# A change to a kernel

A Trainium2 kernel in Tile. Each change is traced through the code before it is run; then its result is given, and at the end why.

## The inputs

From the reference program:

~~~python
D_MODEL = 2048
BATCH = 1
SEQ = 256
DEPTH = 2
N_MIXERS = 2
N_MLA_LAYERS = (DEPTH + 1) // 2
N_GDN_LAYERS = DEPTH // 2
RMS_EPS = 1e-6
MLA_HEADS = 16
MLA_Q_RANK = 512
MLA_KV_RANK = 512
MLA_NOPE_DIM = 128
MLA_ROPE_DIM = 64
MLA_V_DIM = 128
MLA_QK_DIM = MLA_NOPE_DIM + MLA_ROPE_DIM
MLA_IN_DIM = MLA_Q_RANK + MLA_KV_RANK + MLA_ROPE_DIM
ROPE_THETA = 10000.0
Q_BLOCK = 128
GDN_QK_HEADS = 16
GDN_V_HEADS = 32
GDN_HEAD_DIM_K = 128
GDN_HEAD_DIM_V = 128
GDN_KEY_DIM = GDN_QK_HEADS * GDN_HEAD_DIM_K
GDN_VALUE_DIM = GDN_V_HEADS * GDN_HEAD_DIM_V
GDN_CONV_DIM = 2 * GDN_KEY_DIM + GDN_VALUE_DIM
GDN_IN_DIM = GDN_CONV_DIM + GDN_VALUE_DIM + 2 * GDN_V_HEADS
GDN_CONV = 4
GDN_CHUNK = 64
D_FF = 5632
FFN_CONV = 3
kernel_name = "hybrid_mla_gdn_convffn"
_drawn_inputs = setup_inputs
def setup_inputs(seed: int = 0) -> dict:
    key = jax.random.key(seed)
    ks = iter(jax.random.split(key, 32))
    def nrm(shape, scale):
        return jax.random.normal(next(ks), shape, jnp.float32) * scale
    def gain(shape):
        return 1.0 + nrm(shape, 0.02)
    D = D_MODEL
    x = jax.random.normal(next(ks), (BATCH, SEQ, D), jnp.float32)
    offs = jax.random.randint(next(ks), (BATCH, 1), 0, 1024, dtype=jnp.int32)
    positions = (jnp.arange(SEQ, dtype=jnp.int32)[None, :] + offs).astype(jnp.int32)
    nm, ng = N_MLA_LAYERS, N_GDN_LAYERS
    A = jax.random.uniform(next(ks), (ng, GDN_V_HEADS), jnp.float32, 1.0, 16.0)
    dt = jnp.exp(jax.random.uniform(next(ks), (ng, GDN_V_HEADS), jnp.float32,
                                    math.log(1e-3), math.log(0.1)))
    return {
        "x": x,
        "positions": positions,
        "mla_norm": gain((nm, D)),
        "mla_w_in": nrm((nm, D, MLA_IN_DIM), D ** -0.5),
        "mla_q_norm": gain((nm, MLA_Q_RANK)),
        "mla_kv_norm": gain((nm, MLA_KV_RANK)),
        "mla_w_uq": nrm((nm, MLA_Q_RANK, MLA_HEADS * MLA_QK_DIM), MLA_Q_RANK ** -0.5),
        "mla_w_ukv": nrm((nm, MLA_KV_RANK, MLA_HEADS * (MLA_NOPE_DIM + MLA_V_DIM)), MLA_KV_RANK ** -0.5),
        "mla_w_o": nrm((nm, MLA_HEADS * MLA_V_DIM, D), (MLA_HEADS * MLA_V_DIM) ** -0.5),
        "gdn_norm": gain((ng, D)),
        "gdn_w_in": nrm((ng, D, GDN_IN_DIM), D ** -0.5),
        "gdn_conv_w": nrm((ng, GDN_CONV, GDN_CONV_DIM), GDN_CONV ** -0.5),
        "gdn_a_log": jnp.log(A),
        "gdn_dt_bias": dt + jnp.log(-jnp.expm1(-dt)),
        "gdn_out_norm": gain((ng, GDN_HEAD_DIM_V)),
        "gdn_w_o": nrm((ng, GDN_VALUE_DIM, D), GDN_VALUE_DIM ** -0.5),
        "ffn_norm": gain((DEPTH, D)),
        "ffn_w_up": nrm((DEPTH, D, 2 * D_FF), D ** -0.5),
        "ffn_conv_w": nrm((DEPTH, FFN_CONV, 2 * D_FF), FFN_CONV ** -0.5),
        "ffn_conv_b": nrm((DEPTH, 2 * D_FF), 0.01),
        "ffn_w_down": nrm((DEPTH, D_FF, D), D_FF ** -0.5),
        "final_norm": gain((D,)),
    }
def setup_inputs(seed=0):
    import zlib
    import numpy as np
    out = dict(_drawn_inputs(seed))
    spreads = {}
    factors = {'mla_norm': 6.275,
     'mla_q_norm': 8.0,
     'mla_kv_norm': 7.813,
     'gdn_norm': 3.553,
     'gdn_out_norm': 19.327,
     'ffn_conv_b': 32.911,
     'final_norm': 7.635,
     'ffn_norm': 8.0}
    for name, (base, spread) in spreads.items():
        noise = np.random.default_rng([zlib.crc32(name.encode()), seed]).standard_normal(out[name].shape)
        drawn = base * np.exp(spread * noise) if base else spread * noise
        out[name] = __import__('jax').numpy.asarray(drawn.astype(out[name].dtype))
    for name, factor in factors.items():
        out[name] = (out[name] * factor).astype(out[name].dtype)
    return out
~~~

## The kernel

This version passes the check below. Parts that the changes do not touch are left out, as marked.

~~~python
import math
import numpy as np
import concourse.bacc as _bacc
import concourse.bass as bass
import concourse.tile as tile
from concourse import mybir
from concourse.bass_utils import run_bass_kernel_spmd
F32 = mybir.dt.float32
F32R = mybir.dt.float32r
I32 = mybir.dt.int32
AF = mybir.ActivationFunctionType
ALU = mybir.AluOpType
E = mybir.EngineType
ENGINES = {E.PE, E.Activation, E.DVE, E.Pool, E.SP}
AX = mybir.AxisListType
PSUM = bass.MemoryType.PSUM
DRAM = bass.MemoryType.DRAM
P = 128
T = 256
D = 2048
KD = D // P
EPS = 1e-6
MLA_H = 16
RANK = 512
NOPE = 128
ROPE = 64
QK = NOPE + ROPE
THETA = 10000.0
QKH = 16
VH = 32
KEY = 2048
VAL = 4096
CONV_DIM = 2 * KEY + VAL
DFF = 5632
NFT = 2 * DFF // P
NEG = -3.0e38
WB = 4
ORDER = "q0 v0 q1 z0 v1 q2 z1 v2 q3 o0 z2 v3 o1 q4 z3 v4 o2 q5 z4 v5 q6 o3 z5 q7 v6 o4 z6 v7 o5 z7 o6 o7"
V_MLA = 0
V_GDN = V_MLA + 16
V_FFN = V_GDN + 16
V_FIN = V_FFN + 32
V_QN = V_FIN + 16
V_KVN = V_QN + 4
V_ON = V_KVN + 4
V_FCW = V_ON + 1
V_FCB = V_FCW + 2 * 3 * NFT
V_GCW = V_FCB + 2 * NFT
V_ALOG = V_GCW + 4 * (CONV_DIM // P)
V_DTB = V_ALOG + 1
NV = V_DTB + 1
C_ID = 0
C_TRI = 128
C_REST = 256
C_CMASK = 384
C_FREQ = 512
C_SIGN = 513
C_AB = 514
NCONST = 515
def shape_consts():
    c = np.zeros((P, NCONST), np.float32)
    i = np.arange(P)
    c[:, C_ID:C_ID + P] = np.eye(P)
    c[:, C_TRI:C_TRI + P] = i[:, None] <= i[None, :]
    c[:, C_REST:C_REST + P] = i[:, None] > i[None, :]
    c[:, C_CMASK:C_CMASK + P] = np.where(i[None, :] <= i[:, None], 0.0, NEG)
    f = THETA ** (-np.arange(0, ROPE, 2, dtype=np.float64) / ROPE)
    c[:, C_FREQ] = f.astype(np.float32)[i % 32]
    c[:, C_SIGN] = np.where((i // 32) % 2 == 0, -1.0, 1.0)
    c[:, C_AB] = np.where(i < 96, -1.0, 1.0)
    return c
def bc(ap, pos, n):
    a = ap.unsqueeze(pos)
    s = list(a.shape)
    s[pos] = n
    return a.broadcast_to(s)
class Flow:
    def __init__(self, trunk):
        self.t = trunk
        self.steps, self.tasks, self.events = [], [], set()
        self.now = 0
        self.used = {"acc": 0, "m": 0}
    def step(self, load, products, opens=False, needs=None):
        self.steps.append([load, products, opens, needs, None])
    def banks(self, n):
        while self.used["m"] + n > 4:
            yield 1
        self.used["m"] += n
    def release(self, n, of="m"):
        self.used[of] -= n
    def mark(self, *e):
        self.events.add(e)
    def until(self, *e):
        while e not in self.events:
            yield 1
    def spawn(self, gen, wait=1):
        self.tasks.append([self.now + wait, gen])
    def run_tasks(self):
        for task in list(self.tasks):
            if task[0] <= self.now:
                r = next(task[1], None)
                if r is None:
                    self.tasks.remove(task)
                else:
                    task[0] = self.now + r
# ... lines 106 to 125 left out
class Trunk:
    def __init__(self, tc, d, pools):
        self.tc, self.nc, self.d = tc, tc.nc, d
        self.cp, self.wp, self.hp, self.sp, self.acc, self.mp, self.dp = pools
        self.uid = 0
    def n(self, s):
        self.uid += 1
        return f"{s}_{self.uid}"
    def misc(self):
        return self.mp.tile([P, 512], F32, tag="m", name=self.n("m"))
    def setup(self):
        nc, cp = self.nc, self.cp
        self.const = cp.tile([P, NCONST], F32, name="const")
        self.vec = cp.tile([P, NV], F32, name="vec")
        self.h = [self.hp.tile([P, 4, T], F32, name=f"h{g}", tag=f"h{g}") for g in range(4)]
# ... lines 141 to 147 left out
        for nm, v in (("d", 1.0 / D), ("r", 1.0 / RANK)):
            t = cp.tile([P, P], F32, name=f"ones_{nm}")
# ... lines 150 to 152 left out
        for i, v in enumerate((EPS,)):
            t = cp.tile([P, 1], F32, name=f"eps{i}")
            nc.gpsimd.memset(t, v)
            self.eps[v] = t
        t = cp.tile([P, 1], F32, name="warm")
        nc.scalar.activation(t, self.eps[EPS], AF.Identity)
        self.x2 = [self.hp.tile([P, 4, 2, T], F32R, name=f"x2{g}", tag=f"x2{g}") for g in range(4)]
    def weights(self, src, shape, views=None, split=None):
        return self.split(self.load(src, shape), split or shape, views)
    def load(self, src, shape):
        raw = self.wp.tile([P] + shape, F32, tag="raw", name=self.n("raw"), bufs=5)
        for part, sv in (src if isinstance(src, list) else [(slice(None), src)]):
            self.nc.sync.dma_start(raw[:, :, part], sv)
        return raw
    def split(self, raw, shape, views=None):
        nc = self.nc
        wh = self.wp.tile([P] + shape, F32R, tag="wh", name=self.n("wh"), bufs=WB)
        wl = self.wp.tile([P] + shape, F32R, tag="wl", name=self.n("wl"), bufs=WB)
        for dst, of in views or ((lambda t: t, lambda t: t),):
            nc.scalar.activation(dst(wh), of(raw), AF.Copy)
            nc.vector.tensor_tensor(dst(wl), of(raw), dst(wh).bitcast(F32), ALU.subtract)
        return wh, wl
    def chunk(self, w, r0, c0, nk=2, cols=512, views=None):
        return self.weights(w[r0:r0 + nk * P, c0:c0 + cols].rearrange("(k p) m -> p k m", p=P), [nk, cols], views)
    def mm3(self, ps, ws, xs, start, stop):
        wh, wl = ws
        xh, xl = xs
        mm = self.nc.tensor.matmul
        mm(ps, wh, xh, start=start, stop=False, skip_group_check=True)
        mm(ps, wh, xl, start=False, stop=False, skip_group_check=True)
        mm(ps, wl, xh, start=False, stop=stop, skip_group_check=True)
    def banks(self):
        return [self.acc.tile([P, 512], F32, tag="acc", name=self.n("acc")) for _ in range(2)]
    def columns(self, ps, wt, k0, first, last, xs, nk=2):
        wh, wl = wt
        for k in range(nk):
            xh, xl = xs(k0 + k)
            for n in range(4):
                c = slice(n * P, n * P + P)
                self.mm3(ps[n // 2][:, (n % 2) * T:(n % 2) * T + T],
                         (wh[:, k, c], wl[:, k, c]), (xh, xl),
                         first and k == 0 and n % 2 == 0, last and k == nk - 1)
    def wide(self, w, r0, c0, nk, x2, ps=None, last=True):
        mm = self.nc.tensor.matmul
        first = ps is None
        if first:
            ps = [(self.acc if n % 2 else self.mp).tile([P, 512], F32, tag="acc" if n % 2 else "m",
# ... lines 200 to 211 left out
    def x_of(self, k):
        x = self.x2[k // 4][:, k % 4]
        return x[:, 0, :], x[:, 1, :]
    def group_d(self, w, c0, before=None):
        ps = self.banks()
        self.rows(ps, w, 0, c0, KD, self.x_of, before=before)
        return ps
    def rows(self, ps, w, r0, c0, nk, xs, first=True, last=True, before=None):
        for k in range(0, nk, 2):
            if before:
                before(k)
            self.columns(ps, self.chunk(w, r0 + k * P, c0), k, first and k == 0, last and k == nk - 2, xs)
    def norm_begin(self):
        self.sq = self.sp.tile([P, T], F32, tag="sqacc", name=self.n("sqacc"))
    def split_scaled(self, hi, lo, src, w0, tiles):
        nc = self.nc
        for n in tiles:
            nc.scalar.activation(hi[:, n, :], src[:, n, :], AF.Identity, scale=self.vec[:, w0 + n:w0 + n + 1])
        for n in tiles:
            nc.vector.scalar_tensor_tensor(lo[:, n, :], src[:, n, :], self.vec[:, w0 + n:w0 + n + 1],
                                           hi[:, n, :].bitcast(F32), ALU.mult, ALU.subtract)
    def sumsq(self, dst, src, first):
        nc = self.nc
        s = self.sp.tile([P, 4, T], F32, tag="sq4", name=self.n("sq4"))
        nc.gpsimd.tensor_tensor(s, src, src, ALU.mult)
        nc.gpsimd.tensor_tensor(s[:, 0:2, :], s[:, 0:2, :], s[:, 2:4, :], ALU.add)
        if first:
            nc.gpsimd.tensor_tensor(dst, s[:, 0, :], s[:, 1, :], ALU.add)
        else:
            nc.gpsimd.tensor_tensor(s[:, 0, :], s[:, 0, :], s[:, 1, :], ALU.add)
            nc.gpsimd.tensor_tensor(dst, dst, s[:, 0, :], ALU.add)
    def norm_group(self, g, w0):
        self.split_scaled(self.x2[g][:, :, 0, :], self.x2[g][:, :, 1, :], self.h[g], w0 + 4 * g, range(4))
        self.sumsq(self.sq, self.h[g], g == 0)
    def rsqrt(self, dst, sq, ones, eps):
        n = sq.free_size()
        ps = self.misc()
        self.nc.tensor.matmul(ps[:, :n], self.ones[ones], sq, start=True, stop=True)
        self.nc.scalar.activation(dst, ps[:, :n], AF.Sqrt, bias=self.eps[eps])
        self.nc.vector.reciprocal(dst, dst)
    def norm_end(self):
        if self.sq is None:
            return
        self.rstd = self.sp.tile([P, T], F32, tag="rstd", name=self.n("rstd"), bufs=2)
        self.rsqrt(self.rstd, self.sq, "d", EPS)
        self.sq = None
    def residual(self, g, ps):
        for b in range(2):
            hv = self.h[g][:, 2 * b:2 * b + 2, :]
            self.nc.vector.tensor_tensor(hv, ps[b].rearrange("p (n t) -> p n t", t=T), hv, ALU.add)
    def rope_tables(self, pool):
        nc, c = self.nc, self.const
        pi = self.sp.tile([P, T], I32, tag="ropet", name="pos_i", bufs=2)
        nc.gpsimd.dma_start(pi, self.d["positions"].broadcast_to([P, T]))
        a = self.sp.tile([P, T], F32, tag="ropes", name="ang", bufs=2)
        k = self.sp.tile([P, T], F32, tag="ropet", name="angk", bufs=2)
# ... lines 268 to 281 left out
        self.cos = pool.tile([P, T], F32, name="cos")
        self.sin = pool.tile([P, T], F32, name="sin")
# ... lines 284 to 289 left out
    def rope(self, dst, x):
        nc = self.nc
        s = self.sp.tile([P, T], F32, tag="ropes", name=self.n("ropes"), bufs=2)
        t = self.sp.tile([P, T], F32, tag="ropet", name=self.n("ropet"), bufs=2)
        for a, b in ((0, 1), (1, 0), (2, 3), (3, 2)):
            nc.scalar.activation(s[32 * a:32 * a + 32, :], x[32 * b:32 * b + 32, :], AF.Copy)
        nc.vector.tensor_tensor(t, x, self.cos, ALU.mult)
        nc.gpsimd.tensor_tensor(s, s, self.sin, ALU.mult)
        nc.gpsimd.tensor_tensor(dst, t, s, ALU.add)
    def latent(self, ps, w0, nm):
        nc = self.nc
        c = self.mla.tile([P, 4, T], F32, tag="lat", name=f"lat_{nm}")
        hi = self.mla.tile([P, 4, T], F32R, name=f"lath_{nm}")
        lo = self.mla.tile([P, 4, T], F32R, name=f"latl_{nm}")
# ... lines 304 to 306 left out
        s = self.mla.tile([P, T], F32, tag="latsq", name=self.n("latsq"))
        self.sumsq(s, c, True)
        r = self.mla.tile([P, T], F32, tag="latr", name=self.n("latr"))
# ... lines 310 to 318 left out
        ps = self.banks()
# ... lines 320 to 330 left out
        ps = self.banks()
# ... lines 332 to 347 left out
    def attention(self, b):
# ... lines 349 to 352 left out
        scale = QK ** -0.5
        mask = self.const[:, C_CMASK:C_CMASK + P]
        s0 = self.mla.tile([P, 4, P], F32, tag="s0", name=f"s0_{b}")
        s1 = self.mla.tile([P, 4, T], F32, tag="s1", name=f"s1_{b}")
        def score(dst, hh, qs, ke):
            mm(dst, qn[:, hh, qs], kn[:, hh, 0:ke], start=True, stop=False)
            mm(dst, qr[:, hh // 2, qs], kr[:, hh % 2, 0:ke], start=False, stop=True)
        ps = self.misc()
# ... lines 361 to 370 left out
        st = self.mla.tile([P, 2, 4], F32, tag="smax", name=f"smax_{b}")
        z = self.mla.tile([P, 2, 4], F32, tag="ssum", name=f"ssum_{b}")
# ... lines 373 to 380 left out
        pt = self.mla.tile([P, 4, 3, P], F32, tag="pt", name=f"pt_{b}")
        for j, src in enumerate((s0, s1[:, :, 0:P], s1[:, :, P:T])):
# ... lines 383 to 386 left out
        oh = self.mla.tile([P, 4, T], F32R, tag="oh", name=f"oh_{b}", bufs=2)
        ol = self.mla.tile([P, 4, T], F32R, tag="ol", name=f"ol_{b}", bufs=2)
# ... lines 389 to 399 left out
    def mla_out(self, b, o, final):
        for g in range(4):
            ps = self.banks()
            self.rows(ps, self.d["mla_w_o"], b * 512, g * 512, 4, o)
            self.residual(g, ps)
            if final is not None:
                self.norm_group(g, final)
    def mla_layer(self, pool):
# ... lines 408 to 410 left out
        def arrive(k):
            g, n = k // 4, k % 4
            self.load_x(g, n)
            self.split_scaled(self.x2[g][:, :, 0, :], self.x2[g][:, :, 1, :], self.h[g], V_MLA + 4 * g, range(n, n + 2))
            if n == 2:
                self.sumsq(self.sq, self.h[g], g == 0)
# ... lines 417 to 424 left out
        ps = self.misc()
# ... lines 426 to 431 left out
        krx = pool.tile([P, T], F32, name="krx")
        krr = pool.tile([P, T], F32, name="krr")
        self.kr = pool.tile([P, 2, T], F32, name="kr")
# ... lines 435 to 439 left out
        for nm, shape in (("qn", [4, T]), ("qr", [2, T]), ("kn", [4, T]), ("v", [2, 4, P])):
            setattr(self, nm, [pool.tile([P] + shape, F32, name=f"{nm}{i}") for i in range(2)])
        def heads(b):
            for pr in range(2):
                self.mla_q(b, pr)
            for pr in range(2):
                self.mla_kv(b, pr)
# ... lines 447 to 456 left out
    def ffn_conv(self, layer, ps, tile0):
        nc = self.nc
        u = self.ffn.tile([P, 4, T + 2], F32, tag="u", name=self.n("u"), bufs=2)
        self.norm_end()
        c = self.ffn.tile([P, 4, T], F32, tag="conv", name=self.n("conv"), bufs=4)
# ... lines 462 to 473 left out
    def ffn_pair(self, layer, j):
        nc = self.nc
        w = self.d["ffn_w_up"][layer]
        x2 = lambda k: self.x2[k // 4][:, k % 4]
        g = self.ffn_conv(layer, self.wide(w, 0, j * 512, KD, x2), 4 * j)
        nc.scalar.activation(g, g, AF.Silu)
        u = self.ffn_conv(layer, self.wide(w, 0, DFF + j * 512, KD, x2), DFF // P + 4 * j)
        nc.vector.tensor_tensor(u, u, g, ALU.mult)
        a = self.ffn.tile([P, 4, 2, T], F32R, tag="a", name=self.n("a"), bufs=6)
        nc.scalar.activation(a[:, :, 0, :], u, AF.Copy)
        nc.vector.tensor_tensor(a[:, :, 1, :], u, a[:, :, 0, :].bitcast(F32), ALU.subtract)
        return a
    def ffn_down(self, layer, j0, acts, final):
        w = self.d["ffn_w_down"][layer]
        n = len(acts)
        for g in range(4):
            ps = None
            for i, a in enumerate(acts):
                ps = self.wide(w, (j0 + i) * 512, g * 512, 4, lambda k: a[:, k], ps, i == n - 1)
            for i in range(4):
                for half in (0, T):
                    self.nc.vector.tensor_tensor(self.h[g][:, i, :], ps[i][:, half:half + T], self.h[g][:, i, :], ALU.add)
            if final is not None:
                final(g)
    def ffn_layer(self, layer, pool, final):
        self.ffn = pool
        self.ffn_down(layer, 0, [self.ffn_pair(layer, j) for j in range(5)], None)
        acts = [self.ffn_pair(layer, j) for j in range(5, 11)]
        self.norm_begin()
        self.ffn_down(layer, 5, acts, final)
# ... lines 504 to 507 left out
        ps = self.misc()
# ... lines 509 to 518 left out
    def gdn_gates(self, ps):
# ... lines 520 to 522 left out
        tl = lambda i: self.sp.tile([P, T], F32, tag=("ropes", "ropet")[i % 2], name=f"gate{i}", bufs=2)
# ... lines 524 to 531 left out
        al = self.g.tile([P, 1], F32, name="al")
# ... lines 533 to 549 left out
        gt = self.g.tile([P, 2, 64], F32, name="gt")
        yield from self.f.banks(1)
        ps = self.misc()
# ... lines 553 to 560 left out
        ps = self.misc()
        row = self.sp.tile([VH, T], F32, tag="ropes", name="grow", bufs=2)
# ... lines 563 to 568 left out
        for b in range(2):
            v.tensor_scalar(self.cneg[:, 2 * b, :], ps[:, b * VH:b * VH + VH], -1.0, None, ALU.mult)
            v.tensor_tensor(self.cb[:, b, :], ps[:, b * VH:b * VH + VH], gt[:, b, 0:VH], ALU.add)
        v.tensor_copy(self.cneg[:, 1, :], ps[:, 64:64 + VH])
        nc.gpsimd.dma_start(self.grow, row)
        self.f.release(1)
        self.f.mark("gates")
    def gdn_conv(self, ps, tiles, dst):
        nc = self.nc
        yield from self.f.until("rstd")
        self.u_at = (self.u_at + 1) % 2
        u = self.us[self.u_at]
        for b in range(2):
            nc.vector.tensor_tensor(u[:, 2 * b:2 * b + 2, 3:], ps[b].rearrange("p (n t) -> p n t", t=T),
                                    bc(self.rstd, 1, 2), ALU.mult)
        self.f.release(2, "acc")
        yield 1
        for n in range(4):
            w = lambda i: self.vec[:, V_GCW + i * (CONV_DIM // P) + tiles[n]:][:, 0:1]
            nc.scalar.activation(dst[:, n, :], u[:, n, 3:T + 3], AF.Identity, scale=w(3))
            for i in (2, 1, 0):
                nc.vector.scalar_tensor_tensor(dst[:, n, :], u[:, n, i:T + i], w(i), dst[:, n, :], ALU.mult, ALU.add)
            yield 1
        yield 1
        nc.scalar.activation(dst, dst, AF.Silu)
        yield 1
    def gdn_decays(self, b):
        nc = self.nc
        hs = slice(4 * b, 4 * b + 4)
        at = self.g.tile([P, 4, 3, P], F32, tag="at", name=f"at_{b}", bufs=2)
        nl = self.g.tile([P, 4, 2, P], F32, tag="nl", name=f"nl_{b}", bufs=2)
        self.at[b], self.nl[b] = at, nl
        src = self.grow[hs, :].partition_broadcast(P)
        nc.sync.dma_start(at[:, :, 0:2, :].rearrange("p h c i -> p h (c i)"), src)
        nc.sync.dma_start(at[:, :, 2, :], src[:, :, P:T])
        nc.sync.dma_start(nl.rearrange("p h c i -> p h (c i)"), src)
        nc.gpsimd.tensor_tensor(at, at, bc(self.cneg[:, :, hs].rearrange("p c h -> p h c"), 3, P), ALU.add)
        for c in (0, 2):
            nc.gpsimd.affine_select(at[:, :, c, :], at[:, :, c, :], pattern=[[0, 4], [1, P]], base=0,
                                    channel_multiplier=-1, compare_op=ALU.is_ge, fill=-1.0e4)
        nc.gpsimd.tensor_tensor(nl, bc(self.cb[:, :, hs].rearrange("p c h -> p h c"), 3, P), nl, ALU.subtract)
        nc.gpsimd.affine_select(nl, nl, pattern=[[0, 4], [0, 2], [-1, P]], base=0,
                                channel_multiplier=1, compare_op=ALU.is_gt, fill=-1.0e4)
    def gdn_exps(self, b):
        self.nc.scalar.activation(self.at[b], self.at[b], AF.Exp)
        self.nc.scalar.activation(self.nl[b], self.nl[b], AF.Exp)
        self.f.mark("dec", b)
    def gdn_qk(self, b, ps):
        nc = self.nc
        mm = nc.tensor.matmul
        qk = self.g.tile([P, 4, T], F32, tag="qk", name=f"qk_{b}")
        yield from self.gdn_conv(ps, [2 * b, 2 * b + 1, QKH + 2 * b, QKH + 2 * b + 1], qk)
        yield from self.f.until("dec", b)
        at, nl = self.at[b], self.nl[b]
        hs4 = slice(4 * b, 4 * b + 4)
        p21 = self.g.tile([P, 4, P], F32, tag="p21", name=f"p21_{b}", bufs=2)
        sm = self.g.tile([P, 4, 2, 2], F32, tag="sm", name=f"sm_{b}", bufs=2)
        bk = self.g.tile([P, 2, 2, 4], F32, tag="bk", name=f"bk_{b}", bufs=2)
        dk, dq, rk2, rk = (sm[:, i].rearrange("p e c -> p (e c)") for i in range(4))
        self.p21[b], self.bk[b], self.eq[b] = p21, bk, sm[:, 1]
        def grams(e):
            q, k = qk[:, e, :], qk[:, 2 + e, :]
            kk, kq = self.misc(), self.misc()
            for ps, m in ((kk, k), (kq, q)):
                mm(ps[:, 0:T], k[:, 0:P], m, start=True, stop=True)
                mm(ps[:, T:T + P], k[:, P:T], m[:, P:T], start=True, stop=True)
            for c, ps in enumerate((kk, kq)):
                mm(ps[:, 3 * P:4 * P], q[:, c * P:c * P + P], q[:, c * P:c * P + P], start=True, stop=True)
            return kk, kq
        def norms(e, kk, kq):
            hs, es = slice(2 * e, 2 * e + 2), slice(2 * e, 2 * e + 2)
            junk = self.g.tile([P, P], F32, tag="junk", name=f"junk_{b}_{e}")
            for dst, ps, c in ((dk[:, 2 * e:], kk, 0), (dk[:, 2 * e + 1:], kk, 2), (dq[:, 2 * e:], kk, 3),
                               (dq[:, 2 * e + 1:], kq, 3)):
                nc.vector.scalar_tensor_tensor(junk, ps[:, c * P:c * P + P], 1.0, self.ident, ALU.mult, ALU.mult,
                                               accum_out=dst[:, 0:1])
            nc.vector.tensor_scalar(rk2[:, es], dk[:, es], -1.0, -1e-6, ALU.mult, ALU.add)
            nc.vector.reciprocal(rk2[:, es], rk2[:, es])
            for c in range(2):
                nc.vector.scalar_tensor_tensor(nl[:, hs, c, :], bc(kk[:, 2 * c * P:2 * c * P + P], 1, 2),
                                               rk2[:, 2 * e + c:2 * e + c + 1], nl[:, hs, c, :], ALU.mult, ALU.mult)
        def weigh(e, kk, kq):
            hs = slice(2 * e, 2 * e + 2)
            nc.vector.tensor_tensor(p21[:, hs, :], bc(kk[:, P:2 * P], 1, 2), at[:, hs, 1, :], ALU.mult)
            nc.vector.tensor_tensor(at[:, hs].rearrange("p h c i -> p h (c i)"), bc(kq[:, 0:3 * P], 1, 2),
                                    at[:, hs].rearrange("p h c i -> p h (c i)"), ALU.mult)
        yield from self.f.banks(2)
        ps = grams(0)
        yield 1
        norms(0, *ps)
        weigh(0, *ps)
        self.f.release(2)
        yield from self.f.banks(2)
        ps = grams(1)
        yield 1
        norms(1, *ps)
        nc.scalar.activation(rk, rk2, AF.Sqrt, scale=-1.0)
        self.f.mark("sys", b)
        weigh(1, *ps)
        self.f.release(2)
        yield 1
        for i, r in ((0, 3), (1, 2)):
            nc.vector.tensor_tensor(bk[:, i].rearrange("p c (e h) -> p c e h", h=2),
                                    self.beta[:, :, hs4].rearrange("p c (e h) -> p c e h", h=2),
                                    bc(sm[:, r].rearrange("p e c -> p c e"), 3, 2), ALU.mult)
        nc.vector.tensor_scalar(dq, dq, 128 * EPS, 128 * EPS * 1e-6, ALU.mult, ALU.add)
        self.f.mark("kk", b)
    def gdn_decay_line(self):
        yield from self.f.until("gates")
        for b in range(VH // 4):
            if b > 1:
                yield from self.f.until("o", b - 2)
                yield 1
            self.gdn_decays(b)
            self.decays_done += 1
            yield 5
            self.gdn_exps(b)
    def gdn_inverse_line(self):
        for b in range(VH // 4):
            yield from self.f.until("sys", b)
            yield 1
            yield from self.gdn_invert(b)
            yield 2
            self.f.mark("inv", b)
    def gdn_invert(self, b):
        nc = self.nc
        e = nc.gpsimd
        nl = self.nl[b]
        n = self.decays_done
        dr = [self.dp.tile([4, 8, 32, 32], F32, tag=f"inv{i}", name=f"inv{i}_{b}", bufs=2) for i in range(2)]
        t = self.g.tile([32, 32, 32], F32, tag="ti", name=f"ti_{b}")
        tmp = self.g.tile([32, 256], F32, tag="tmp", name=f"tmp_{b}")
        for a in range(4):
            s = slice(32 * a, 32 * a + 32)
            nc.sync.dma_start(dr[0][a].rearrange("s i j -> i s j"), nl[s, :, :, s].rearrange("p h c j -> p (h c) j"))
        nc.sync.dma_start(t, dr[0].rearrange("a s i j -> (a s) i j"))
        e.memset(t.rearrange("p i j -> p (i j)")[:, 0:1024:33], 1.0)
        for i in range(1, 31):
            m = 31 - i
            tv = tmp[:, 0:m * i].rearrange("p (r c) -> p r c", c=i)
            e.tensor_tensor(tv, t[:, i + 1:, i:i + 1].broadcast_to([32, m, i]),
                            t[:, i:i + 1, 0:i].broadcast_to([32, m, i]), ALU.mult)
            e.tensor_tensor(t[:, i + 1:, 0:i], t[:, i + 1:, 0:i], tv, ALU.add)
            if i in (8, 16):
                yield 6
        e.dma_start(dr[1].rearrange("a s i j -> (a s) i j"), t)
        yield 6 + 3 * (self.decays_done - n)
        if b:
            yield from self.f.until("merge", b - 1)
        for a in range(4):
            nc.sync.dma_start(self.tl[32 * a:32 * a + 32, :, 32 * (a % 2):32 * (a % 2) + 32], dr[1][a].rearrange("s i j -> i s j"))
    def gdn_merge(self, b):
        nc = self.nc
        mm = nc.tensor.matmul
        ut, tl = self.ut, self.tl
        nl = self.nl[b].rearrange("p h c j -> p (h c) j")
        quad = [slice(32 * a, 32 * a + 32) for a in range(4)]
        for a, c in enumerate(quad):
            nc.vector.transpose(ut[c, :, c], tl[c, :, quad[a % 2]])
        yield 1
        y = self.g.tile([P, 8, 64], F32, tag="y", name=f"y_{b}")
        yield from self.f.banks(1)
        p1 = self.misc()
        for lo in (0, 64):
            a, c = slice(lo, lo + 32), slice(lo + 32, lo + 64)
            for s in range(8):
                mm(p1[a, s * 32:s * 32 + 32], nl[c, s, a], ut[c, s, c], start=True, stop=True)
        yield 1
        for lo in (0, 64):
            a = slice(lo, lo + 32)
            nc.vector.tensor_copy(y[a, :, 0:32], p1[a, 0:256].rearrange("p (s j) -> p s j", j=32))
        self.f.release(1)
        yield 1
        yield from self.f.banks(1)
        p2 = self.misc()
        for lo in (0, 64):
            a = slice(lo, lo + 32)
            for s in range(8):
                mm(p2[a, s * 32:s * 32 + 32], tl[a, s, 0:32], y[a, s, 0:32], start=True, stop=True)
        yield 1
        for lo in (0, 64):
            a, c = slice(lo, lo + 32), slice(lo + 32, lo + 64)
            nc.vector.tensor_copy(ut[a, :, c], p2[a, 0:256].rearrange("p (s j) -> p s j", j=32))
        self.f.release(1)
        nc.vector.transpose(tl[quad[1], :, quad[0]], ut[quad[0], :, quad[1]])
        yield 1
        yield from self.f.banks(1)
        p4 = self.misc()
        lo, hi = slice(0, 64), slice(64, P)
        v = lambda ps: ps[lo, :].rearrange("p (s j) -> p s j", j=64)
        for s in range(8):
            mm(v(p4)[:, s, :], nl[hi, s, lo], ut[hi, s, hi], start=True, stop=True)
        yield 1
        nc.vector.tensor_copy(y[lo], v(p4))
        self.f.release(1)
        yield 1
        yield from self.f.banks(1)
        p5 = self.misc()
        for s in range(8):
            mm(v(p5)[:, s, :], tl[lo, s, :], y[lo, s, :], start=True, stop=True)
        self.f.mark("merge", b)
        yield 1
        nc.vector.tensor_copy(ut[lo, :, hi], v(p5))
        self.f.release(1)
        yield 1
    def gdn_heads(self, b):
        nc = self.nc
        mm = nc.tensor.matmul
        f = self.f
        yield from f.until("inv", b)
        yield 1
        yield from self.gdn_merge(b)
        yield from f.until("x", b)
        yield 1
        x, at = self.x[b], self.at[b]
        hv = lambda ps: ps.rearrange("p (h c) -> p h c", c=P)
        def solve(t):
            ps = self.misc()
            for h in range(4):
                mm(hv(ps)[:, h, :], self.ut[:, 2 * h + t, :], x[:, t, h, :], start=True, stop=True)
            return ps
        yield from f.banks(1)
        ps = solve(0)
# ... lines 792 to 796 left out
        ps = self.misc()
# ... lines 798 to 800 left out
        t = self.g.tile([P, 4, P], F32, tag="x1", name=f"x1_{b}")
        nc.vector.tensor_tensor(t, hv(ps), bc(self.bk[b][:, 1, 1, :], 2, P), ALU.mult)
        f.release(1)
        nc.vector.tensor_tensor(x[:, 1], x[:, 1], t, ALU.add)
        yield 1
        yield from f.banks(1)
        ps = solve(1)
        yield 1
        nc.scalar.activation(x[:, 1], hv(ps), AF.Copy)
        f.release(1)
        while self.z_end[b] > f.now + 3:
            yield 1
        yield 1
        s = self.g.tile([P, 2, 4], F32, tag="os", name=f"os_{b}")
        r = self.g.tile([P, 2, 4], F32, tag="or", name=f"or_{b}")
# ... lines 816 to 825 left out
        junk = self.g.tile([P, P], F32, tag="osq", name=f"osq_{b}")
# ... lines 827 to 830 left out
        for t in range(2):
            nc.vector.scalar_tensor_tensor(r[:, t, :].rearrange("p (e h) -> p e h", h=2),
                                           s[:, t, :].rearrange("p (e h) -> p e h", h=2), 1.0 / 128,
                                           bc(self.eq[b][:, :, t], 2, 2), ALU.mult, ALU.add)
        nc.scalar.activation(r, r, AF.Sqrt)
        yield 1
        nc.vector.reciprocal(r, r)
        yield from f.until("z", b)
        z = self.z[b]
        for t in range(2):
# ... lines 841 to 844 left out
            if t == 0:
                yield 1
        yield 1
        oh = self.g.tile([P, 4, T], F32R, tag="oh", name=f"gh_{b}", bufs=2)
        ol = self.g.tile([P, 4, T], F32R, tag="ol", name=f"gl_{b}", bufs=2)
        w = self.vec[:, V_ON:V_ON + 1]
        for pr in range(2):
# ... lines 852 to 860 left out
            nc.scalar.activation(oh[:, hs, :], pv, AF.Identity, scale=w)
            nc.vector.scalar_tensor_tensor(ol[:, hs, :], pv, w, oh[:, hs, :].bitcast(F32), ALU.mult, ALU.subtract)
            f.release(1)
        self.go[b] = oh, ol
        f.mark("y", b)
    def gdn_v(self, b, ps):
        nc = self.nc
        f = self.f
        vt = self.g.tile([P, 4, T], F32, tag="vt", name=f"vt_{b}")
        yield from self.gdn_conv(ps, [2 * QKH + 4 * b + n for n in range(4)], vt)
        yield from f.until("kk", b)
        if b:
            yield from f.until("o", b - 1)
        x = self.g.tile([P, 2, 4, P], F32, tag="x", name=f"x_{b}")
        self.x[b] = x
        for t in range(2):
            yield from f.banks(1)
            ps = self.misc()
            for n in range(4):
                nc.tensor.transpose(ps[:, n * P:n * P + P], vt[:, n, t * P:t * P + P], self.ident)
            yield 1
            nc.vector.tensor_tensor(x[:, t], ps.rearrange("p (n c) -> p n c", c=P),
                                    bc(self.bk[b][:, 0, t, :], 2, P), ALU.mult)
            f.release(1)
        f.mark("x", b)
    def gdn_z(self, b, ps):
        if b:
            yield from self.f.until("y", b - 1)
        z = self.g.tile([P, 2, 4, P], F32, tag="z", name=f"z_{b}")
        for t in range(2):
            self.nc.scalar.activation(z[:, t].rearrange("p h c -> p (h c)"), ps[t], AF.Silu, scale=self.rcol[:, t:t + 1])
        self.z[b] = z
        self.f.release(2, "acc")
        self.f.mark("z", b)
        return
        yield
    def gdn_residual(self, g, ps, final):
        self.residual(g, ps)
        self.f.release(2, "acc")
        if final is not None:
            if g == 0:
                self.norm_begin()
            self.norm_group(g, final)
        return
        yield
    def gdn_layer(self, pool):
        nc = self.nc
        mm = nc.tensor.matmul
        self.g = pool
        self.decays_done = 0
        self.us = [pool.tile([P, 4, T + 3], F32, name=f"us{i}") for i in range(2)]
        self.u_at = 0
        for u in self.us:
            nc.gpsimd.memset(u[:, :, 0:3], 0.0)
        self.ut = pool.tile([P, 8, P], F32, name="ut")
        self.tl = pool.tile([P, 8, 64], F32, name="tl")
        for t in (self.ut, self.tl):
            nc.gpsimd.memset(t, 0.0)
        self.rcol = pool.tile([P, 2], F32, name="rcol")
        self.beta = pool.tile([P, 2, VH], F32, name="beta")
        self.cneg = pool.tile([P, 3, VH], F32, name="cneg")
        self.cb = pool.tile([P, 2, VH], F32, name="cb")
        self.grow = self.dp.tile([VH, T], F32, name="grow_dram")
        self.rstd = self.sp.tile([P, T], F32, tag="rstd", name="rstd_gdn", bufs=2)
        nb = VH // 4
        for nm in ("at", "nl", "p21", "bk", "eq", "x", "z", "go", "z_end"):
            setattr(self, nm, {})
        f = self.f = Flow(self)
        sq, self.sq = self.sq, None
        w_in, w_o = self.d["gdn_w_in"], self.d["gdn_w_o"]
        rows = lambda w, r, n, c0, c: w[r * P:r * P + n * P, c0:c0 + c].rearrange("(k p) m -> p k m", p=P)
        def products(n, k, xs, start, stop):
            def go(wh, wl):
                if start:
                    n["ps"] = self.banks()
                self.columns(n["ps"], (wh, wl), k, start, stop, xs)
                if stop:
                    f.spawn(n["end"](n["ps"]))
            return go
        def qk(b):
            n = {"end": lambda ps: self.gdn_qk(b, ps)}
            for k in range(0, KD, 2):
                def load(k=k):
                    r = rows(w_in, k, 2, 0, 2 * KEY)
                    return self.load([(slice(i * 256, i * 256 + 256), r[:, :, i * KEY + b * 256:i * KEY + b * 256 + 256])
                                      for i in range(2)], [2, 512])
                f.step(load, products(n, k, self.x_of, k == 0, k == KD - 2), k == 0)
                if b == 0 and k >= KD - 6 and k < KD - 2:
                    gates((k - KD + 6) * 4)
        gate = {}
        def gates(k0):
            def go(wh, wl):
                if k0 == 0:
                    f.used["m"] += 1
                    gate["ps"] = self.misc()
                for k in range(8):
                    self.mm3(gate["ps"][:, 0:T], (wh[:, k, :], wl[:, k, :]), self.x_of(k0 + k), k0 + k == 0, k0 + k == KD - 1)
                if k0:
                    f.spawn(self.gdn_gates(gate["ps"]))
            f.step(lambda: self.load(rows(w_in, k0, 8, CONV_DIM + VAL - 64, P), [8, P]), go)
        def v(b):
            n = {"end": lambda ps: self.gdn_v(b, ps)}
            for k in range(0, KD, 2):
                f.step(lambda k=k: self.load(rows(w_in, k, 2, 2 * KEY + b * 512, 512), [2, 512]),
                       products(n, k, self.x_of, k == 0, k == KD - 2), k == 0)
        def z(b):
            n = {}
            for k in range(0, KD, 2):
                def go(wh, wl, k=k):
                    if k == 0:
                        n["ps"] = self.banks()
                    ps = n["ps"]
                    for kk in range(2):
                        xh, xl = self.x_of(k + kk)
                        for t in range(2):
                            s = slice(t * P, t * P + P)
                            mm(ps[t], xh[:, s], wh[:, kk, :], start=k + kk == 0, stop=False)
                            mm(ps[t], xh[:, s], wl[:, kk, :], start=False, stop=False)
                            mm(ps[t], xl[:, s], wh[:, kk, :], start=False, stop=k + kk == KD - 1)
                    if k == KD - 2:
                        f.spawn(self.gdn_z(b, ps))
                f.step(lambda k=k: self.load(rows(w_in, k, 2, CONV_DIM + b * 512, 512), [2, 512]), go, k == 0)
            self.z_end[b] = len(f.steps)
        def out(b):
            xs = lambda k: (self.go[b][0][:, k, :], self.go[b][1][:, k, :])
            for g in range(4):
                n = {"end": lambda ps, g=g: self.gdn_residual(g, ps, V_FFN + 16 if b == nb - 1 else None)}
                for k in (0, 2):
                    def go(wh, wl, k=k, n=n):
                        products(n, k, xs, k == 0, k == 2)(wh, wl)
                    f.step(lambda k=k, g=g: self.load(rows(w_o, 4 * b + k, 2, g * 512, 512), [2, 512]), go, k == 0, ("y", b))
        for part in ORDER.split():
            {"q": qk, "v": v, "z": z, "o": out}[part[0]](int(part[1]))
        f.spawn(self.gdn_norms(sq), 0)
        f.spawn(self.gdn_decay_line(), 1)
# ... lines 996 to 999 left out
    def final_group(self, g):
        nc = self.nc
        if g == 0:
            self.y = [self.hp.tile([P, 4, T], F32, name=f"y{i}", tag=f"x2{i}") for i in range(4)]
            self.last_sq = self.sp.tile([P, 4, T], F32, tag="sq4", name="last_sq")
            self.r_last = self.sp.tile([P, 2], F32, tag="rlast", name="rlast")
# ... lines 1006 to 1014 left out
    def finish(self):
        nc = self.nc
        ps = self.misc()
# ... lines 1018 to 1024 left out
        ps = self.misc()
# ... lines 1026 to 1028 left out
        rc = self.sp.tile([P, T], F32, tag="rstd", name="rstd_last", bufs=2)
# ... lines 1030 to 1039 left out
        for n in range(4):
# ... lines 1041 to 1043 left out
            if n % 2:
                self.store(11 + n, self.y[3][:, n - 1:n + 1, :])
    def store(self, n, src):
        r = n * P
        self.nc.sync.dma_start(self.d["out"][r:r + src.shape[1] * P, :].rearrange("(c p) t -> p c t", p=P), src)
def body(tc, d):
    from contextlib import ExitStack
    with ExitStack() as es:
        pool = lambda name, bufs=1, **kw: es.enter_context(tc.tile_pool(name=name, bufs=bufs, **kw))
# ... lines 1053 to 1056 left out
        with tc.tile_pool(name="mla", bufs=1) as mp:
            t.mla_layer(mp)
        with tc.tile_pool(name="ffn0", bufs=1) as fp:
            t.ffn_layer(0, fp, lambda g: t.norm_group(g, V_GDN))
        with tc.tile_pool(name="gdn", bufs=1) as gp:
            with tc.manual_schedule(engines=ENGINES):
                t.gdn_layer(gp)
        with tc.tile_pool(name="ffn1", bufs=1) as fp:
# ... lines 1065 to 1084 left out
def kernel(**inputs):
    ins = layout(inputs)
    nc = _bacc.Bacc("TRN2", target_bir_lowering=False, num_devices=1)
    d = {k: nc.dram_tensor(f"in_{k}_dram", v.shape, mybir.dt.from_np(v.dtype), kind="ExternalInput").ap()
         for k, v in ins.items()}
    d["out"] = nc.dram_tensor("out_0_dram", (D, T), F32, kind="ExternalOutput").ap()
    with tile.TileContext(nc, schedule_with_timeline_sim=True) as tc:
        body(tc, d)
    r = run_bass_kernel_spmd(nc, [{f"in_{k}_dram": v for k, v in ins.items()}], core_ids=[0])
    return np.ascontiguousarray(r.results[0]["out_0_dram"].T)[None]
~~~

## The check

Each version is built for the chip and then run in the instruction-level simulator with its race detector on. The run must end, and the outputs must be finite and agree with the reference within bounds. A version can fail by a data race, a semaphore race, a deadlock, NaN or inf, wrong values, a read of memory that it has not written, or a refusal by the build. The simulator fills memory that was never written with NaN and refuses most reads of bytes that still belong to an earlier tile. Tile gives a tile its slot at its first write; tiles of one tag take their slots in the order in which the code first writes them, while other ready work may be reordered; a deadlock over slots is found when the kernel is built. The race detector takes semaphore waits and drains, with what follows from them, as order. Queue order serves between TensorE's matmuls and transposes, except in the row-tile case below; on another engine it does not order a compute instruction's write after an earlier compute instruction's read, whatever the distance. It also counts as data races, when nothing orders them, two engines on one PSUM bank and 32-partition quadrant, reads included; two matmuls from different row tiles of one tiling mode into one bank and quadrant; and two Pool instructions in which different Q7 cores both read or both write the same 16 partitions, the cores being counted from each operand's start partition. A wait on an engine's compute instruction covers its earlier compute instructions. Most reads of SBUF or PSUM bytes last written under another tensor's name are refused, padding included.

## Change 1, to the kernel above

~~~diff
--- before.py
+++ after.py
@@ -573,51 +573,60 @@
         nc.gpsimd.dma_start(self.grow, row)
         self.f.release(1)
         self.f.mark("gates")
-    def gdn_conv(self, ps, tiles, dst):
+    def gdn_conv(self, ps, tiles, nm, after):
         nc = self.nc
         yield from self.f.until("rstd")
-        self.u_at = (self.u_at + 1) % 2
-        u = self.us[self.u_at]
+        while not self.us:
+            yield 1
+        u = self.us.pop(0)
         for b in range(2):
             nc.vector.tensor_tensor(u[:, 2 * b:2 * b + 2, 3:], ps[b].rearrange("p (n t) -> p n t", t=T),
                                     bc(self.rstd, 1, 2), ALU.mult)
         self.f.release(2, "acc")
         yield 1
+        yield from self.f.until(*after)
+        dst = self.g.tile([P, 4, T], F32, tag=nm, name=self.n(nm))
         for n in range(4):
             w = lambda i: self.vec[:, V_GCW + i * (CONV_DIM // P) + tiles[n]:][:, 0:1]
             nc.scalar.activation(dst[:, n, :], u[:, n, 3:T + 3], AF.Identity, scale=w(3))
             for i in (2, 1, 0):
                 nc.vector.scalar_tensor_tensor(dst[:, n, :], u[:, n, i:T + i], w(i), dst[:, n, :], ALU.mult, ALU.add)
             yield 1
+        self.us.append(u)
         yield 1
         nc.scalar.activation(dst, dst, AF.Silu)
         yield 1
+        return dst
     def gdn_decays(self, b):
         nc = self.nc
-        hs = slice(4 * b, 4 * b + 4)
         at = self.g.tile([P, 4, 3, P], F32, tag="at", name=f"at_{b}", bufs=2)
         nl = self.g.tile([P, 4, 2, P], F32, tag="nl", name=f"nl_{b}", bufs=2)
         self.at[b], self.nl[b] = at, nl
-        src = self.grow[hs, :].partition_broadcast(P)
+        src = self.grow[4 * b:4 * b + 4, :].partition_broadcast(P)
         nc.sync.dma_start(at[:, :, 0:2, :].rearrange("p h c i -> p h (c i)"), src)
         nc.sync.dma_start(at[:, :, 2, :], src[:, :, P:T])
         nc.sync.dma_start(nl.rearrange("p h c i -> p h (c i)"), src)
-        nc.gpsimd.tensor_tensor(at, at, bc(self.cneg[:, :, hs].rearrange("p c h -> p h c"), 3, P), ALU.add)
+        yield 2
+        for h in range(4):
+            for c in range(3):
+                nc.scalar.activation(at[:, h, c, :], at[:, h, c, :], AF.Exp, bias=self.cneg[:, c, 4 * b + h:4 * b + h + 1])
+            for c in range(2):
+                nc.scalar.activation(nl[:, h, c, :], nl[:, h, c, :], AF.Exp, bias=self.cb[:, c, 4 * b + h:4 * b + h + 1],
+                                     scale=-1.0)
+            if h % 2:
+                yield 1
         for c in (0, 2):
             nc.gpsimd.affine_select(at[:, :, c, :], at[:, :, c, :], pattern=[[0, 4], [1, P]], base=0,
-                                    channel_multiplier=-1, compare_op=ALU.is_ge, fill=-1.0e4)
-        nc.gpsimd.tensor_tensor(nl, bc(self.cb[:, :, hs].rearrange("p c h -> p h c"), 3, P), nl, ALU.subtract)
+                                    channel_multiplier=-1, compare_op=ALU.is_ge, fill=0.0)
         nc.gpsimd.affine_select(nl, nl, pattern=[[0, 4], [0, 2], [-1, P]], base=0,
-                                channel_multiplier=1, compare_op=ALU.is_gt, fill=-1.0e4)
-    def gdn_exps(self, b):
-        self.nc.scalar.activation(self.at[b], self.at[b], AF.Exp)
-        self.nc.scalar.activation(self.nl[b], self.nl[b], AF.Exp)
+                                channel_multiplier=1, compare_op=ALU.is_gt, fill=0.0)
+        self.decays_done += 1
+        yield 2
         self.f.mark("dec", b)
     def gdn_qk(self, b, ps):
         nc = self.nc
         mm = nc.tensor.matmul
-        qk = self.g.tile([P, 4, T], F32, tag="qk", name=f"qk_{b}")
-        yield from self.gdn_conv(ps, [2 * b, 2 * b + 1, QKH + 2 * b, QKH + 2 * b + 1], qk)
+        qk = yield from self.gdn_conv(ps, [2 * b, 2 * b + 1, QKH + 2 * b, QKH + 2 * b + 1], "qk", ("kk", b - 1))
         yield from self.f.until("dec", b)
         at, nl = self.at[b], self.nl[b]
         hs4 = slice(4 * b, 4 * b + 4)
@@ -662,10 +671,11 @@
         ps = grams(1)
         yield 1
         norms(1, *ps)
-        nc.scalar.activation(rk, rk2, AF.Sqrt, scale=-1.0)
         self.f.mark("sys", b)
         weigh(1, *ps)
         self.f.release(2)
+        yield 1
+        nc.scalar.activation(rk, rk2, AF.Sqrt, scale=-1.0)
         yield 1
         for i, r in ((0, 3), (1, 2)):
             nc.vector.tensor_tensor(bk[:, i].rearrange("p c (e h) -> p c e h", h=2),
@@ -676,13 +686,9 @@
     def gdn_decay_line(self):
         yield from self.f.until("gates")
         for b in range(VH // 4):
-            if b > 1:
-                yield from self.f.until("o", b - 2)
-                yield 1
-            self.gdn_decays(b)
-            self.decays_done += 1
-            yield 5
-            self.gdn_exps(b)
+            yield from self.f.until("o", b - 2)
+            yield 1
+            yield from self.gdn_decays(b)
     def gdn_inverse_line(self):
         for b in range(VH // 4):
             yield from self.f.until("sys", b)
@@ -712,9 +718,8 @@
             if i in (8, 16):
                 yield 6
         e.dma_start(dr[1].rearrange("a s i j -> (a s) i j"), t)
-        yield 6 + 3 * (self.decays_done - n)
-        if b:
-            yield from self.f.until("merge", b - 1)
+        yield 6 + self.decays_done - n
+        yield from self.f.until("merge", b - 1)
         for a in range(4):
             nc.sync.dma_start(self.tl[32 * a:32 * a + 32, :, 32 * (a % 2):32 * (a % 2) + 32], dr[1][a].rearrange("s i j -> i s j"))
     def gdn_merge(self, b):
@@ -777,6 +782,7 @@
         f = self.f
         yield from f.until("inv", b)
         yield 1
+        yield from f.until("solved", b - 1)
         yield from self.gdn_merge(b)
         yield from f.until("x", b)
         yield 1
@@ -805,6 +811,7 @@
         yield 1
         yield from f.banks(1)
         ps = solve(1)
+        f.mark("solved", b)
         yield 1
         nc.scalar.activation(x[:, 1], hv(ps), AF.Copy)
         f.release(1)
@@ -845,6 +852,7 @@
             if t == 0:
                 yield 1
         yield 1
+        yield from f.until("out", b - 2)
         oh = self.g.tile([P, 4, T], F32R, tag="oh", name=f"gh_{b}", bufs=2)
         ol = self.g.tile([P, 4, T], F32R, tag="ol", name=f"gl_{b}", bufs=2)
         w = self.vec[:, V_ON:V_ON + 1]
@@ -866,12 +874,10 @@
     def gdn_v(self, b, ps):
         nc = self.nc
         f = self.f
-        vt = self.g.tile([P, 4, T], F32, tag="vt", name=f"vt_{b}")
-        yield from self.gdn_conv(ps, [2 * QKH + 4 * b + n for n in range(4)], vt)
+        vt = yield from self.gdn_conv(ps, [2 * QKH + 4 * b + n for n in range(4)], "vt", ("x", b - 1))
         yield from f.until("kk", b)
-        if b:
-            yield from f.until("o", b - 1)
-        x = self.g.tile([P, 2, 4, P], F32, tag="x", name=f"x_{b}")
+        yield from f.until("o", b - 2)
+        x = self.g.tile([P, 2, 4, P], F32, tag="x", name=f"x_{b}", bufs=2)
         self.x[b] = x
         for t in range(2):
             yield from f.banks(1)
@@ -884,8 +890,7 @@
             f.release(1)
         f.mark("x", b)
     def gdn_z(self, b, ps):
-        if b:
-            yield from self.f.until("y", b - 1)
+        yield from self.f.until("y", b - 1)
         z = self.g.tile([P, 2, 4, P], F32, tag="z", name=f"z_{b}")
         for t in range(2):
             self.nc.scalar.activation(z[:, t].rearrange("p h c -> p (h c)"), ps[t], AF.Silu, scale=self.rcol[:, t:t + 1])
@@ -909,7 +914,6 @@
         self.g = pool
         self.decays_done = 0
         self.us = [pool.tile([P, 4, T + 3], F32, name=f"us{i}") for i in range(2)]
-        self.u_at = 0
         for u in self.us:
             nc.gpsimd.memset(u[:, :, 0:3], 0.0)
         self.ut = pool.tile([P, 8, P], F32, name="ut")
@@ -926,6 +930,9 @@
         for nm in ("at", "nl", "p21", "bk", "eq", "x", "z", "go", "z_end"):
             setattr(self, nm, {})
         f = self.f = Flow(self)
+        for e in ("kk", "x", "o", "merge", "solved", "y", "out"):
+            f.mark(e, -1)
+            f.mark(e, -2)
         sq, self.sq = self.sq, None
         w_in, w_o = self.d["gdn_w_in"], self.d["gdn_w_o"]
         rows = lambda w, r, n, c0, c: w[r * P:r * P + n * P, c0:c0 + c].rearrange("(k p) m -> p k m", p=P)
@@ -986,8 +993,10 @@
             for g in range(4):
                 n = {"end": lambda ps, g=g: self.gdn_residual(g, ps, V_FFN + 16 if b == nb - 1 else None)}
                 for k in (0, 2):
-                    def go(wh, wl, k=k, n=n):
+                    def go(wh, wl, k=k, g=g, n=n):
                         products(n, k, xs, k == 0, k == 2)(wh, wl)
+                        if g == 3 and k == 2:
+                            f.mark("out", b)
                     f.step(lambda k=k, g=g: self.load(rows(w_o, 4 * b + k, 2, g * 512, 512), [2, 512]), go, k == 0, ("y", b))
         for part in ORDER.split():
             {"q": qk, "v": v, "z": z, "o": out}[part[0]](int(part[1]))
~~~

### Trace

1. Hunks, in order.
   - `gdn_conv` pops `u` from the list `self.us` (two tiles), waits for `after`, allocates `dst` under tag `nm`, appends `u` back and returns `dst`.
   - `gdn_decays` becomes a generator. Twenty ScalarE `AF.Exp` with bias `cneg`/`cb` replace the two Pool adds and the two whole-tile Exps. The `affine_select`s now follow Exp with `fill=0.0`.
   - `gdn_qk` waits for `("kk", b-1)`, and the Sqrt into `rk` moves after `weigh(1)`.
   - `gdn_decay_line`, `gdn_invert`: negative indices replace `if b`; the pacing changes.
   - `gdn_heads`: waits for `solved` b-1 and `out` b-2, and marks `solved`.
   - `gdn_v`: `vt` waits for `x` b-1; `x` gets `bufs=2` and waits for `o` b-2.
   - `gdn_z`: `if b` goes.
   - `gdn_layer`: events -1 and -2 are marked; `out` is marked at g 3, k 2.

2. `gdn_conv`: can one `u` serve two users? `self.us.pop(0)` removes it, and `self.us.append(u)` follows the last tap's emission. A third convolution loops on `while not self.us`. Columns 0:3 keep their memset, since writes go to `3:`. The list closes this.

3. Can the holders lock the flow? The trips run as follows.
   - q0 and v0 pop both tiles and wait for pre-marked events, so both finish.
   - q1 pops and waits for `kk` 0, which needs only `dec` 0 and banks. v1 pops and waits for `x` 0, which needs `kk` 0 and the pre-marked `o` -2.
   - q2 takes whichever tile returns first.
   - Middle: q4 waits for `kk` 3, hence `dec` 3, hence `o` 1. That needs v1, which precedes q4 in `ORDER`. v4 waits for `x` 3, again needing `o` 1.
   - Last: q7 needs `kk` 6, hence `o` 4 and v4, which comes earlier. v7 needs `x` 6, likewise `o` 4.
   
   Each wait points to earlier parts. The mark of `o` and the spawning of the heads are in lines left out.

4. The new wait for `out` b-2 before `oh`/`ol`: `y` 2 needs `out` 0, and o0 precedes z2. `y` 3 needs `out` 1, and o1 precedes z3. `y` 7 needs `out` 5, and `ORDER` ends "v7 o5 z7". `f.mark("out", b)` comes after the products that read `self.go[b]`, so the two slots turn over after their readers. No cycle appears.

5. Tile order. `qk` b is first written after `kk` b-1, and all the grams of b-1 are emitted before that mark. `vt` b is first written after `x` b-1, and its four transposes per t precede that mark. With two slots, `x` b reuses the slot of b-2 after `o` b-2. Previously one slot waited for `o` b-1, so the same event serves as the end of use.

6. `ut` is one tile. May merge b overwrite it under solve(1) of b-1? `yield from f.until("solved", b - 1)` precedes `gdn_merge`, and the mark follows the emitted matmuls. `tl` stays behind `merge` b-1, marked after p5's matmuls. Both hold.

7. Do heads b and b-1 collide on the single `os` and `or`? Heads b must pass its merge and the `z_end[b]` wait, by when z b-1 has been issued many steps earlier. The lines writing `s` are left out; nothing printed shows a reversed order.

8. Sqrt moved: `rk` is read as `sm[:, 3]` in the `bk` loop, one yield after the Sqrt. `rk2` was written in both `norms` calls. `sys` guards `nl`, whose writers are done by then. Nothing reads `rk` early.

9. Operands. Bias `self.cneg[:, c, 4*b+h:4*b+h+1]` is F32 `[128,1]`, and `at[:, h, c, :]` is `[128,128]`. The Trainium skill's ScalarE page gives `func(scale * in + bias)`, so `scale=-1.0` yields cb - grow, as the removed subtract did. `at` and `nl` are filled by the three DMAs, and the writers of `cneg` and `cb` precede the `gates` mark. All are legal and written.

10. Space: `x` grows by 4096 bytes per partition. The printed tiles, rounded, are: constants 7392, `h` and `x2` 49152, weights 53248, `sp` 11296, making 121088. The gdn pool is about 87936: `us` 8320, `at` 12288, `nl` 8192, `oh` and `ol` 16384, `x` 8192, `qk`, `vt`, `z`, `ut`, `ti` and `p21` 4096 each, and the rest about 9984. The sum is 209024, against about 208 KiB given by the Trainium skill's SBUF page. About 3,800 bytes remain for tiles in lines left out, so a refusal is not shown.

11. Values ahead of the mask. Before, masked entries became -1.0e4 and Exp gave 0. Now Exp meets the raw differences. For `at` c=0, partition j, column i, the argument is grow_i - g_j, and entries with i < j are kept out only afterwards. How large can they be? `gdn_gates` is partly left out, but the printed names (`V_ALOG`, `V_DTB`, `C_TRI`) and inputs indicate a cumulative sum over 128 rows of -A·softplus(a + dt_bias).

12. Numbers: A is drawn from 1 to 16, mean 8.5. `gdn_norm` is scaled by 3.553, so a has a spread near 3.5. dt_bias is about log(dt), from -6.9 to -2.3. The mean softplus is a few tenths: 0.3 × 8.5 ≈ 2.5 per row, about 320 over 127 rows. At j = 127, i = 0 the argument is about +320 for a typical head, and far more for A near 16. fp32 exp overflows past 88.7, so ScalarE writes +inf into `at`.

13. `nl` does the same: exp(cb_i - grow_j) for j > i, with cb carrying only an added `gt` term. `at` c=1 sums two decays and stays at or below zero.

14. Do the infinities reach arithmetic? `affine_select(..., fill=0.0)` covers c=0, c=2 and all of `nl`, with the right triangles, before `dec` is marked. `weigh` and `norms` wait for `dec`. If the select is a true select, final outputs stay finite. Still, the infinities are written and then read by Pool, and the check counts NaN or inf as a failure, on the way as well as in an output. This fault comes with every schedule, in the first decay block.

15. Weighing: the flow waits, slots and operands close, and the space sum leaves under 4 KiB unproven. The overflow is data-driven and met at b = 0, ahead of any slot reuse. The forecast is inf in `at`/`nl` from Exp before the mask. A pass remains possible if only the outputs are tested for finiteness, since the select's zeros close the values.

Verdict before the run: it produces NaN or inf (chance of passing: 42 in 100).

### Result

The version produced NaN or inf.

~~~text
NonfiniteError: dt.float32@at_0_10697_set:[[1536, 128], [1, 128]]_acted has 2232 nonfinite elements, 13.623046875%
~~~

## Trying a fix

Steps 11 to 14 found this fault: the 2232 nonfinite elements of `at_0` lie in one acted [128, 128] Exp output, 13.62 percent of 16384. The triangle must leave before Exp, and `nl` needs the same cure, with fills that no bias can lift.

~~~diff
--- before.py
+++ after.py
@@ -608,4 +608,9 @@
         nc.sync.dma_start(nl.rearrange("p h c i -> p h (c i)"), src)
         yield 2
+        for c in (0, 2):
+            nc.gpsimd.affine_select(at[:, :, c, :], at[:, :, c, :], pattern=[[0, 4], [1, P]], base=0,
+                                    channel_multiplier=-1, compare_op=ALU.is_ge, fill=-1.0e30)
+        nc.gpsimd.affine_select(nl, nl, pattern=[[0, 4], [0, 2], [-1, P]], base=0,
+                                channel_multiplier=1, compare_op=ALU.is_gt, fill=1.0e30)
         for h in range(4):
             for c in range(3):
@@ -616,9 +621,4 @@
             if h % 2:
                 yield 1
-        for c in (0, 2):
-            nc.gpsimd.affine_select(at[:, :, c, :], at[:, :, c, :], pattern=[[0, 4], [1, P]], base=0,
-                                    channel_multiplier=-1, compare_op=ALU.is_ge, fill=0.0)
-        nc.gpsimd.affine_select(nl, nl, pattern=[[0, 4], [0, 2], [-1, P]], base=0,
-                                channel_multiplier=1, compare_op=ALU.is_gt, fill=0.0)
         self.decays_done += 1
         yield 2
~~~

Masked entries of `at` reach Exp as -1.0e30 plus a bias, those of `nl` as a bias minus 1.0e30, and both give 0. Kept entries are the earlier differences, at most about zero. No yield, tile or byte is added, so the flow's waits and the space stay as built. The Exps now wait for Pool, which is emitted before them. The remaining risk is a race or stale slot in later blocks that the early stop hid. Chance of passing: 84 in 100.

The patched version passed the check.

The run confirms that with both selects ahead of `AF.Exp` no nonfinite value remains and the later blocks pass; the patched version was not run on a chip. It cures the fault. It gives up starting the Exps straight after the loads, ahead of Pool's three selects. The fill of `nl` was not tested apart. A cap at zero on the biased argument before Exp may also serve, with the old selects kept behind it; it was not run, and it leaves the kept values alone only if none of them lies above zero, which rests for `nl` on the `gt` term in lines left out.

## Why change 1 failed

The deciding rule is that an activation's result must be finite when it is written, and not only the outputs. It comes from the check and its message. Before the change, the same selects set the masked entries to `-1.0e4` ahead of Exp, which made them 0.

On a chip the infinities would also arise, and a true select would zero them. Whether they would do harm there was not run.

The trace in hindsight. The forecast was right. Steps 11 to 14 decided it. Step 4 misquotes `ORDER`, which ends "v7 o5 z7 o6 o7"; o5 still precedes z7, so its conclusion stands. Step 1 speaks of two Pool adds; the one on `nl` was an `ALU.subtract`, as step 9 has it.

Recounted: 7392 + 49152 + 53248 + 11296 = 121088, plus 87936 is 209024, leaving about 3,800 of about 212,800 bytes.

Steps 11 to 13 inferred the cumulative sum from names, as `gdn_gates` is partly left out, and step 12's 320 was an estimate. Steps 3, 7 and 10 also rested on left-out lines.

The first result settles step 15's doubt: non-finite values count on the way. It also shows that the version builds, so the space doubt of step 10 is closed. What follows the first Exps was not reached in that run; the patched version, with the same waits and tiles, went through it and passed.

To carry over. When a mask is moved from before an Exp to after it, work out the largest argument among the entries the mask used to hide. Past about 88.7 in fp32 the Exp itself yields inf, even if a later fill of zero would remove it.
